# A change to a kernel

A Trainium2 kernel in Tile. Each change is traced through the code before it is run; then its result is given, and at the end why.

## The inputs

From the reference program:

~~~python
D_MODEL = 1024
BATCH = 1
SEQ = 1024
DEPTH = 1
GRID_W = 64
CTX_LEN = 256
S5_WIDTH = 512
S5_GROUP_CH = 16
S5_GROUPS = S5_WIDTH // S5_GROUP_CH
S5_STATE = 64
DT_MIN = 1e-3
DT_MAX = 1e-1
CONV_WIDTH = 512
CONV_K = 3
N_EXPERT_GROUPS = 4
EXPERTS_PER_GROUP = 8
N_EXPERTS = N_EXPERT_GROUPS * EXPERTS_PER_GROUP
EXPERT_FF = 512
TOP_K_IN_GROUP = 2
EXPERT_BLOCK = 128
IN_PROJ_WIDTH = S5_WIDTH + 3 * CONV_WIDTH + 2 * D_MODEL
ALPHA = (2.0 * DEPTH) ** 0.25
BETA = (8.0 * DEPTH) ** -0.25
LN_EPS = 1e-6
POS_BASE = 10000.0
kernel_name = 'hybrid_s5_shortconv_hmoe_prefix_block'
~~~

The reference program's inputs, by name, type and shape:

~~~text
x: float32 [1, 1024, 1024]
c: float32 [1, 1024]
ctx: float32 [1, 256, 1024]
c_ctx: float32 [1024]
w_ada: float32 [1, 1024, 6144]
b_ada: float32 [1, 6144]
w_in: float32 [1, 1024, 4096]
s5_log_dt_f: float32 [1, 32]
s5_a_re_f: float32 [1, 32, 64]
s5_a_im_f: float32 [1, 32, 64]
s5_b_re_f: float32 [1, 32, 64, 16]
s5_b_im_f: float32 [1, 32, 64, 16]
s5_c_re_f: float32 [1, 32, 16, 64]
s5_c_im_f: float32 [1, 32, 16, 64]
s5_log_dt_b: float32 [1, 32]
s5_a_re_b: float32 [1, 32, 64]
s5_a_im_b: float32 [1, 32, 64]
s5_b_re_b: float32 [1, 32, 64, 16]
s5_b_im_b: float32 [1, 32, 64, 16]
s5_c_re_b: float32 [1, 32, 16, 64]
s5_c_im_b: float32 [1, 32, 16, 64]
s5_d: float32 [1, 32, 16]
s5_w_glu_val: float32 [1, 512, 1024]
s5_w_glu_gate: float32 [1, 512, 1024]
conv_w: float32 [1, 3, 512]
conv_w_out: float32 [1, 512, 1024]
w_o: float32 [1, 1024, 1024]
ln1_g: float32 [1, 1024]
ln1_b: float32 [1, 1024]
router_w_group: float32 [1, 1024, 4]
router_b_group: float32 [1, 4]
router_w_expert: float32 [1, 1024, 32]
router_b_expert: float32 [1, 32]
exp_w_gate: float32 [1, 32, 1024, 512]
exp_w_up: float32 [1, 32, 1024, 512]
exp_w_down: float32 [1, 32, 512, 1024]
ln2_g: float32 [1, 1024]
ln2_b: float32 [1, 1024]
~~~

## The kernel

This version passes the check below. Parts that the changes do not touch are left out, as marked.

~~~python
import math
from itertools import count
from contextlib import ExitStack
import concourse.bass as bass
import concourse.tile as tile
from concourse import mybir
from concourse.masks import make_identity
from concourse._compat import with_exitstack
F32 = mybir.dt.float32
F32R = mybir.dt.float32r
BF16 = mybir.dt.bfloat16
I32 = mybir.dt.int32
AF = mybir.ActivationFunctionType
ALU = mybir.AluOpType
AX = mybir.AxisListType
PSUM = bass.MemoryType.PSUM
DRAM = bass.MemoryType.DRAM
P = 128
T = 1024
D = 1024
NT = T // P
NK = D // P
NE = 32
FF = 512
NPAIR = 16
CH = 8
NJ = T // CH
NJC = 32
ALPHA = 2.0 ** 0.25
EPS = 1e-6
SLOTS = 128
NB = 8
BIG = 128.0
HUGE = 1e30
MAGIC = 12582912.0
# ... lines 36 to 43 left out
def block_kernel(ctx: ExitStack, tc: tile.TileContext, I, out):
    nc = tc.nc
    V, S, G, PE = nc.vector, nc.scalar, nc.gpsimd, nc.tensor
    def pool(stack, name, bufs=1, **kw):
        return stack.enter_context(tc.tile_pool(name=name, bufs=bufs, reuse_waits="tile", **kw))
# ... lines 49 to 51 left out
    def dram(name, shape, dtype=F32):
        return scratch.tile(shape, dtype, tag=name, name=name)
    def sb(pl, name, shape, dtype=F32, **kw):
        return pl.tile(shape, dtype, tag=kw.pop("tag", name), name=name, **kw)
# ... lines 56 to 65 left out
    ident = sb(const, "ident", [P, P])
# ... lines 67 to 75 left out
    S.activation(sc, sc, AF.Silu)
    def split(hi, lo, src, eng=None):
        S.activation(hi, src, AF.Copy)
        (eng or V).tensor_tensor(lo, src, hi.bitcast(F32), op=ALU.subtract)
    def mm3(ps, a, b, first, last):
        PE.matmul(ps, a[0], b[0], start=first, stop=False)
        PE.matmul(ps, a[0], b[1], start=False, stop=False)
        PE.matmul(ps, a[1], b[0], start=False, stop=last)
    def warm(ps, us):
        for _ in range(round(us / 0.425)):
            PE.matmul(ps[:, 0:256], ident, ident.unsqueeze(1).to_broadcast([P, 2, P]), start=True, stop=True)
    def ln_stats(pl, src):
        st = sb(pl, "st", [P, 2, 6])
        V.bn_stats(st[:, 0, :], src[:, 0:512])
        V.bn_stats(st[:, 1, :], src[:, 512:1024])
        mv = sb(pl, "mv", [P, 2])
        V.bn_aggr(mv, st)
        ve = sb(pl, "ve", [P, 1])
        V.tensor_scalar(ve, mv[:, 1:2], EPS, None, op0=ALU.add)
        rs = sb(pl, "rs", [P, 1])
        G.tensor_tensor(rs, ve, neghalf, op=ALU.pow)
        return mv[:, 0:1], rs
# ... lines 98 to 116 left out
    MARK = object()
    def prep_small(sp, sa, sbm):
        sh = [P, 2, NPAIR]
        def t(name):
            return sb(sp, name, sh, bufs=1)
        are, aim = sa[:, 0:2, :], sa[:, 2:4, :]
# ... lines 123 to 237 left out
        def bro(ap):
            return ap.unsqueeze(3).to_broadcast([P, 2, NPAIR, 16])
# ... lines 240 to 254 left out
    GN, DN = 6, 4
    RW, XT, XN, MR = {}, {}, {}, {}
    SEQ = [0, 1, 2, ("c", 0), ("c", 1), 3, 4, 5, 6, 7]
    def load_x(x):
        if x < len(SEQ):
            k = SEQ[x]
            XT[x] = sb(lp, "xt", [P, D], bufs=4)
            ld(XT[x], I["x"][k] if type(k) is int else I["ctx"][k[1]])
    def load_g(g):
        RW["g", g] = sb(rawp, "raw", [P, 2, NK, P], bufs=GN)
        ld(RW["g", g], I["w_ada"][2 * g:2 * g + 2].rearrange("n p k c -> p n k c"))
    def load_d(d):
        RW["d", d] = sb(rawp, "rawd", [P, NK, P], bufs=DN)
        ld(RW["d", d], I["w_ada"][2 * GN + d])
    def load_u(i):
        RW["u", i] = sb(ep, "raw", [P, 2, 512], bufs=2)
        ld(RW["u", i], I["w_u"][i])
    mt_ps = sb(ps1, "mt", [P, 16, 2])
    ROW = {}
    def ada_pe(g):
        w = RW.pop(("g", g))
        pr = sb(ps1, "pu", [P, 512], bufs=2)
        for k in range(NK):
            PE.matmul(pr[0:2, 0:256], sc[:, k, :], w[:, :, k, :], start=(k == 0), stop=(k == NK - 1))
        ROW[g] = sb(rawp, "row", [2, 256], bufs=3)
        S.activation(ROW[g], pr[0:2, 0:256], AF.Copy)
        if g:
            ada_tp(g - 1)
    def ada_tp(g):
        for z in range(2):
            PE.transpose(mt_ps[:, 2 * g + z, :], ROW[g][:, z * P:(z + 1) * P], ident[0:2, 0:2])
    def ada_dve(d):
        w = RW.pop(("d", d))
        acc = sb(rawp, "acc", [P, 2, P], bufs=DN)
        for k in range(NK):
            for v in range(2):
                if k == 0:
                    V.tensor_scalar(acc[:, v], w[:, 0, :], sc[:, 0, v:v + 1], None, op0=ALU.mult)
                else:
                    V.scalar_tensor_tensor(acc[:, v], w[:, k, :], sc[:, k, v:v + 1], acc[:, v], op0=ALU.mult, op1=ALU.add)
                yield
        ACC.append(acc)
    def ada_sum(d):
        for v in range(2):
            PE.matmul(mt_ps[:, 2 * GN + d, v:v + 1], ACC[d][:, v], ones, start=True, stop=True)
    ACC = []
    PP = {}
    def pos_pe(x):
        if x < len(SEQ) and type(SEQ[x]) is int:
            PP[x] = sb(ps1, "pp", [P, 512], bufs=2)
            PE.matmul(PP[x], sel[:, SEQ[x], :], cemb, start=True, stop=True)
    def pos_pool(x):
        if x < len(SEQ) and type(SEQ[x]) is int:
            G.tensor_tensor(XT[x][:, 0:512], XT[x][:, 0:512], posr, op=ALU.add)
    def ln_a(x):
        if x >= len(SEQ):
            return
        xt = XT[x]
        if x in PP:
            V.tensor_add(xt[:, 512:1024], xt[:, 512:1024], PP.pop(x))
            ld(xs_d[SEQ[x]], xt)
        MR[x] = ln_stats(lp, xt)
    def ln_n(x):
        if x < len(SEQ):
            XN[x] = sb(lp, "xn", [P, D], bufs=3)
            V.tensor_scalar(XN[x], XT.pop(x), *MR.pop(x), op0=ALU.subtract, op1=ALU.mult)
    TM = {}
    TP = {}
    def ln_p(x):
        if x < len(SEQ):
            xn = XN.pop(x)
            for q in range(2):
                TP[x, q] = sb(ps1, "tp", [P, 4, P], bufs=3)
                if q == 0 and x in (0, 2, 5):
                    warm(TP[x, q].rearrange("p a b -> p (a b)"), (0.85, 0, 2.1, 0, 0, 1.3)[x])
                for z in range(4):
                    PE.transpose(TP[x, q][:, z, :], xn[:, (4 * q + z) * P:(4 * q + z + 1) * P], ident)
    def ln_m(x):
        if x < len(SEQ):
            which = 0 if type(SEQ[x]) is int else 1
            for q in range(2):
                pt = TP.pop((x, q))
                TM[x, q] = sb(lp, "tm", [P, 4, P], bufs=3)
                for z in range(4):
                    c = 4 * q + z
                    S.activation(TM[x, q][:, z, :], pt[:, z, :], AF.Identity,
                                 scale=modT[:, 8 + c, which:which + 1], bias=modT[:, c, which:which + 1])
    def ln_t(x):
        ln_p(x)
        ln_m(x)
    def ln_h(x, q, eng):
        if x >= len(SEQ):
            return
        k = SEQ[x]
        off = k * P if type(k) is int else CO + k[1] * P
        tm = TM.pop((x, q))
        a, b = hh[:, 4 * q:4 * q + 4, off:off + P], hl[:, 4 * q:4 * q + 4, off:off + P]
        V.tensor_copy(a, tm)
        eng.tensor_tensor(b, tm, a.bitcast(F32), op=ALU.subtract)
    wuh = sb(wup, "wuh", [P, NK, 512], F32R)
    wul = sb(wup, "wul", [P, NK, 512], F32R)
    def split_u(i, eng):
        split(wuh[:, 2 * i:2 * i + 2], wul[:, 2 * i:2 * i + 2], RW.pop(("u", i)), eng)
    def gemm_x(i, mid=None):
        pu = sb(ps1, "pu", [P, 512], bufs=2)
        if mid:
            warm(pu, 1.3)
        for k in range(NK):
            if mid and k == 4:
                mid()
            mm3(pu, (hh[:, k, i * P:(i + 1) * P], hl[:, k, i * P:(i + 1) * P]), (wuh[:, k, :], wul[:, k, :]), k == 0, k == NK - 1)
        S.activation(uj[:, :, i, :], pu.rearrange("p (g c) -> p g c", c=16), AF.Copy)
    UT, UC = {}, {}
    def ctx_gemm(m):
        pu = sb(ps1, "pu", [P, 512], bufs=2)
        for k in range(NK):
            mm3(pu[:, 0:256], (wuh[:, k, m * P:(m + 1) * P], wul[:, k, m * P:(m + 1) * P]),
                (hh[:, k, CO:T], hl[:, k, CO:T]), k == 0, k == NK - 1)
        UT[m] = sb(lp, "ut", [P, 256])
        S.activation(UT[m], pu[:, 0:256], AF.Copy)
    def ctx_t1(m):
        UC[m] = ucj[m % 2]
        for q in range(2):
            pt = sb(ps1, "tp", [P, 4, P], bufs=3)
            for z in range(4):
                s_ = 4 * q + z
                PE.transpose(pt[0:NJC, z, :], UT[m][:, s_ * NJC:(s_ + 1) * NJC], ident)
            V.tensor_copy(UC[m][:, :, 4 * q:4 * q + 4, :].rearrange("p g s c -> p s g c"),
                          pt[0:NJC].rearrange("p s (g c) -> p s g c", c=16))
    def ctx_t2(m):
        pt = sb(ps1, "tp", [P, 512], bufs=3)
        for z in range(8):
            PE.transpose(pt[:, z * NJC:(z + 1) * NJC], UC[m][:, z].rearrange("p s c -> p (s c)"), ident[0:NJC, 0:NJC])
        split(uch[:, 8 * m:8 * m + 8], ucl[:, 8 * m:8 * m + 8], pt[:, 0:256].rearrange("p (a b) -> p a b", a=8))
    UNITS = [("m", 0), ("m", 1), ("m", 2)]
# ... lines 390 to 392 left out
    COL = {"z": 0, "b": 4, "c": 8, "m": 12}
    UW, WS = {}, {}
    def load_unit(i):
        if i < len(UNITS):
            UW[i] = sb(rawq, "raw", [P, NK, P])
            ld(UW[i], I["w_r"][COL[UNITS[i][0]] + UNITS[i][1]])
    def split_unit(i, eng=G):
        if i < len(UNITS):
            WS[i] = sb(wq, "wh", [P, NK, P], F32R), sb(wq, "wl", [P, NK, P], F32R)
            split(*WS[i], UW.pop(i), eng)
    CO = T - 2 * P
    small = prep_small(lp, sa, sbm)
    def chain(*gens):
        for g in gens:
            yield from g
    def run(g):
        for _ in g:
            pass
    def weave2(*gens):
        live = list(gens)
        while live:
            for g in list(live):
                if next(g, live) is live:
                    live.remove(g)
# ... lines 417 to 437 left out
    def take(g, n):
        for _ in range(n):
            if next(g, MARK) is MARK:
                return
            yield
# ... lines 443 to 476 left out
    hl = sb(hp, "hl", [P, NK, T], F32R)
# ... lines 478 to 503 left out
        for _ in take(small, (12, 0, 1, 1, 1, 1, 1, 2, 40, 0)[x]):
# ... lines 505 to 523 left out
    def half_mm(i, n):
        pg = sb(psg, f"g{n}", [P, 512])
        wh, wl = WS[i]
        for k in range(NK):
            mm3(pg, (wh[:, k, :], wl[:, k, :]), (hh[:, k, n * 512:(n + 1) * 512], hl[:, k, n * 512:(n + 1) * 512]),
                k == 0, k == NK - 1)
        if n:
            del WS[i]
        return pg
    CV = {}
    def post(i, n, pg):
# ... lines 535 to 544 left out
        elif kind == "c":
            v = CV[m][0]
            V.tensor_mul(v[:, c], pg, v[:, c])
            if n:
# ... lines 549 to 552 left out
                L = T - P
                def edge(t_, t0):
                    return t_[:, t0 * P:(t0 + 1) * P].rearrange("p (r j) -> p r j", j=8)
# ... lines 556 to 564 left out
    DF = []
    def later(dst, src):
        DF.append((dst, src))
    def flush():
        for dst, src in DF:
            ld(dst, src)
        DF.clear()
    def half(before=(), after=()):
# ... lines 573 to 595 left out
    QN = 4
    full = [P, QN, CH, 16]
# ... lines 598 to 603 left out
        def pw(r):
            return tab[:, d, r, sl, lo:lo + CH].unsqueeze(3).to_broadcast(full)
        def mt(ap):
            return ap[:, sl].unsqueeze(2).to_broadcast(full)
# ... lines 608 to 639 left out
        rr = []
# ... lines 641 to 662 left out
            rh, rl = (sb(sk, f"r{x}{d}", [P, QN, 2, P], F32R) for x in "hl")
# ... lines 664 to 669 left out
        kh, kl = (sb(sk, f"k{x}", [32, QN, 272], F32R) for x in "hl")
# ... lines 671 to 673 left out
    def prep_m(q):
        for s in range(CH):
            ld(w_d[q][:, :, s * 16:(s + 1) * 16, 256:384].rearrange("n g c x -> (n g) c x"),
               k_d[q].rearrange("n q (h c) x -> (n q h) c x", h=2)[:, :, (8 - s) * 16:(16 - s) * 16])
        yield
    AR = {}
    def ada_to(raw, pl):
        AR["raw"], AR["pl"] = raw, pl
    BR = {}
# ... lines 683 to 687 left out
            BR[q // 2] = [sb(AR["pl"], "br", [1, 2 * P])]
# ... lines 689 to 691 left out
            acc = sb(AR["pl"], "acc", [P, P])
# ... lines 693 to 697 left out
            BR[q // 2].append(sb(AR["pl"], "mr", [1, 2 * P]))
# ... lines 699 to 710 left out
    AQ = []
    def ada_start():
        g_ = next(aq, None)
        if g_ is not None:
            AQ.append(g_)
            next(g_)
    def ada_slot(more, lag=0):
        while len(AC) > lag:
            next(AC.pop(0), None)
        if AQ:
            AC.append(AQ.pop(0))
            next(AC[-1])
        if more:
            ada_start()
    AC = []
    ada_to((rawq, "raw"), acp)
    HP = 20
    before, after = [[] for _ in range(HP + 8)], [[] for _ in range(HP + 8)]
# ... lines 729 to 755 left out
    WT, UP, VJ = {}, {}, {}
    def in_w(pr):
        if pr < NPAIR:
            WT[pr] = sb(s5w, "w", [P, 2, 2, 384], F32R, bufs=3)
            for n in range(2):
                ld(WT[pr][:, n].bitcast(F32), w_d[pr // 4][n, 2 * (pr % 4):2 * (pr % 4) + 2].rearrange("g s c -> s g c"))
    def in_a(pr, pt):
        for h in range(2):
            g = 2 * pr + h
            PE.transpose(pt[:, h * P:(h + 1) * P], uj[:, g].rearrange("p s c -> p (s c)"), ident)
        uh, ul = sb(s5w, "uh", [P, 2, P], F32R), sb(s5w, "ul", [P, 2, P], F32R)
        split(uh, ul, pt[:, 0:256].rearrange("p (a b) -> p a b", a=2))
        UP[pr] = uh, ul
    def in_b(pr):
# ... lines 770 to 788 left out
    def in_c(pr, pt):
# ... lines 790 to 792 left out
        for dr in range(4):
            PE.transpose(pv[:, dr, :], vj[:, dr].rearrange("p a b -> p (a b)"), ident)
        for dr in range(4):
            PE.transpose(pc[:, dr, :], vjc[:, dr].rearrange("p a b -> p (a b)"), ident[0:NJC, 0:NJC])
        for d in range(2):
            for src, dst, n in ((pv, vs, NJ), (pc, vc, NJC)):
                s_ = src[:, 2 * d:2 * d + 2, :]
                o_ = dst[:, 1:n + 1, :].rearrange("p j (d r q) -> p d r q j", d=2, r=2)[:, d, :, pr, :]
                if n == NJ:
# ... lines 802 to 804 left out
    def scan_step(buf, i):
        cur, new = (buf[:, i + x, :].rearrange("p (d r q) -> p d r q", d=2, r=2) for x in range(2))
        t = [sb(s5w, f"sa{d}", [P, 2, 2, NPAIR], bufs=2) for d in range(2)]
        for d in range(2):
            V.tensor_tensor(t[d], cur[:, d].unsqueeze(2).to_broadcast([P, 2, 2, NPAIR]), kc[:, d], op=ALU.mult)
        for r in range(2):
            for d in range(2):
                V.tensor_tensor(new[:, d], new[:, d], t[d][:, r], op=ALU.add)
# ... lines 813 to 820 left out
        pt = sb(pst, "t", [P, 512])
# ... lines 822 to 831 left out
    def scans():
        for i in range(NJC):
            scan_step(vc, i)
            yield
        V.tensor_copy(vs[:, 0, :], vc[:, NJC, :])
        yield
        for i in range(NJ):
            scan_step(vs, i)
            yield
    sc_ = scans()
    def steps(n):
        for _ in range(n):
            next(sc_, None)
        yield
# ... lines 846 to 856 left out
    RS = {}
    def ro_w(pr):
        if pr < NPAIR:
            for h in range(2):
                s_ = slice(64 * h, 64 * h + 64)
                for n in range(2):
                    ld(rpad[pr % 2][s_, n, :, h * P:(h + 1) * P].bitcast(F32), r_d[n, pr, s_])
    def ro_a(pr):
        if pr < NPAIR:
            sh_, sl_ = RS[pr] = sb(rp, "ssh", [P, 4, P], F32R), sb(rp, "ssl", [P, 4, P], F32R)
            for d in range(2):
                src = vs[:, 0:NJ, :].rearrange("p j (d r q) -> p d r q j", d=2, r=2)[:, d, :, pr, :]
                if d == 1:
                    src = src[:, :, ::-1]
                split(sh_[:, 2 * d:2 * d + 2], sl_[:, 2 * d:2 * d + 2], src, V if d and pr > 12 else G)
        yield
    def ro_b(pr):
        r = rpad[pr % 2]
        sh_, sl_ = RS.pop(pr)
        py = sb(pst, "t", [P, 512])[:, 0:256]
        warm(py, {0: 1.7, 9: 1.3, 12: 1.3, 13: 4.0, 15: 0.85}.get(pr, 0))
        for dr in range(4):
            mm3(py, (sh_[:, dr, :], sl_[:, dr, :]), (r[:, 0, dr, :], r[:, 1, dr, :]), dr == 0, dr == 3)
# ... lines 880 to 905 left out
    gts = ExitStack()
    gt = pool(gts, "gt", 2, side="right")
    ph4 = ExitStack()
    ga = pool(ph4, "ga", 3, side="right")
# ... lines 910 to 917 left out
    def ya_t(m):
        for q in range(2):
            pt = sb(pst, "t", [P, 4, P])
            for z in range(4):
                PE.transpose(pt[:, z, :], ys[:, m, 4 * q + z, :], ident)
            split(yh[:, m, q * 512:(q + 1) * 512], yl[:, m, q * 512:(q + 1) * 512], pt.rearrange("p a b -> p (a b)"))
    WN = ("w_cout", "w_gate", "w_val")
    GR, WG, SG, PS = {}, {}, {}, {}
    def glu_load(m, xs=(1, 2, 0)):
        for x in xs if m < NK else ():
            GR[m, x] = sb(ga, "gr", [P, 4, P])
            ld(GR[m, x], I[WN[x]][m])
    def glu_split(m, xs=(1, 2, 0), eng=V):
        for x in xs if m < NK else ():
            WG[m, x] = sb(gw if x else gw2, f"wh{x}", [P, 4, P], F32R), sb(gw if x else gw2, f"wl{x}", [P, 4, P], F32R)
            split(*WG[m, x], GR.pop((m, x)), eng)
    def vb_load(i):
        GR["v", i] = sb(ga, "gr", [P, 512])
        ld(GR["v", i], vb_d[i // 2, :, (i % 2) * 512:(i % 2 + 1) * 512])
    def vb_split(i, eng):
        m, c = i // 2, slice((i % 2) * 512, (i % 2 + 1) * 512)
        split(vh[:, m, c], vl[:, m, c], GR.pop(("v", i)), eng)
    def sig_load(m, n):
        if m < NK:
            SG[m, n] = sb(gt, "sga", [P, 512]), sb(gt, "sgb", [P, 512])
            for t_, r in zip(SG[m, n], (m, 8 + m)):
                ld(t_, sig_d[r, :, n * 512:(n + 1) * 512])
    def glu_mm(m, n, x, ks=range(4)):
        if ks[0] == 0:
            PS[m, n, x] = sb(psA, ("po", "pg")[x], [P, 512]) if x < 2 else sb(pst, "t", [P, 512])
        a, b = WG[m, x]
        rh, rl = (yh, yl) if x else (vh, vl)
        c = slice(n * 512, (n + 1) * 512)
        for k in ks:
            mm3(PS[m, n, x], (a[:, k, :], b[:, k, :]), (rh[:, k, c], rl[:, k, c]), k == 0, k == 3)
    def glu_post(m, n):
        sga, sgb = SG.pop((m, n))
        po, pg, pv = (PS.pop((m, n, x)) for x in range(3))
        sgm = sb(gt, "sgm", [P, 512])
        S.activation(sgm, pg, AF.Sigmoid)
        V.tensor_mul(sgm, sgm, sga)
        V.tensor_mul(sgb, po, sgb)
        V.tensor_mul(sga, pv, sgm)
        V.tensor_add(sga, sga, sgb)
        for z in range(4):
            split(MG[4 * n + z][:, 0, m, :], MG[4 * n + z][:, 1, m, :], sga[:, z * P:(z + 1) * P])
    VO = [0, 2, 4, 6, 1, 3, 5, 7]
    vl_ = iter(VO)
    def vb_step(i, eng):
        vb_split(VO[i], eng)
        x = next(vl_, None)
        if x is not None:
            vb_load(x)
    glu_load(0, (0,))
# ... lines 972 to 1022 left out
    MG = [sb(bigp, "raw", [P, 2, NK, P], F32R) for _ in range(NT)]
# ... lines 1024 to 1027 left out
    for m in range(NK):
# ... lines 1029 to 1033 left out
        for n in range(2):
# ... lines 1035 to 1044 left out
            if m == 4 and n == 0:
                OW = [sb(hia, "hi", [P, D]) for _ in range(3)]
# ... lines 1047 to 1055 left out
    op = pool(ph5, "wo", side="right")
    q1 = pool(ph5, "rq", side="right")
    def granule(x, dtype=F32R):
        a, b = (hip if x < NK - 3 else hia, lop) if x < NK else (hi2, lo2)
        return sb(a, "hi", [P, D], dtype), sb(b, "lo", [P, D], dtype)
# ... lines 1061 to 1065 left out
    WO = [None] * NK
    def wo_hi(i):
        WO[i] = granule(i)
        S.activation(WO[i][0], OW[i], AF.Copy)
    def wo_lo(i, eng):
        eng.tensor_tensor(WO[i][1], OW[i], WO[i][0].bitcast(F32), op=ALU.subtract)
# ... lines 1072 to 1078 left out
    psb = pool(ph5, "psb", 2, space=PSUM)
    lg = sb(q1, "lg", [P, NT, 36])
    NX = 3
    ld(xgs[0], mod_d[0].partition_broadcast(P))
    TT, X1, H2, XA_ = {}, {}, {}, {}
    def load_xa(i):
        XA_[i] = sb(gt, "sga", [P, 512]), sb(gt, "sgb", [P, 512])
        for n in range(2):
            ld(XA_[i][n], xs_d[i, :, n * 512:(n + 1) * 512])
# ... lines 1088 to 1091 left out
    bc = {}
    for n, nm in ((1, "sh2"), (2, "sc2")):
        bc[nm] = sb(op, nm, [P, D])
        ld(bc[nm], mod_d[n].partition_broadcast(P))
    V.tensor_scalar(bc["sc2"], bc["sc2"], 1.0, None, op0=ALU.add)
    rw = sb(op, "rw", [P, NK, 36])
    ld(rw, I["w_rt"])
    rb = sb(op, "rb", [P, 36])
    ld(rb, I["b_rt"].partition_broadcast(P))
    ii = sb(o2, "ht", [P, NK, P], bufs=1)[:, 0:2].rearrange("p a b -> p (a b)").bitcast(I32)
    G.iota(ii, [[1, 2 * P]], base=0, channel_multiplier=0)
    V.tensor_copy(iota, ii)
    V.tensor_copy(iotab, ii)
    i128 = sb(q1, "i128", [P, 8])
    V.tensor_scalar(i128, iota[:, 0:8], -BIG, None, op0=ALU.add)
    io8 = iota[:, 0:8]
    pid = nbm
    G.iota(pid, [[0, 1]], base=0, channel_multiplier=1)
    pidf = sb(q1, "pidf", [P, 1])
    V.tensor_copy(pidf, pid)
    lt = sb(q1, "lt", [P, P], BF16)
    V.tensor_scalar(lt, iota[:, 0:P], pidf, None, op0=ALU.is_gt)
    onb = sb(q1, "onb", [P, P], BF16)
    V.memset(onb, 1.0)
    mb = sb(q1, "mb", [P, NT, NE], BF16)
    V.tensor_scalar(vals[:, :, :, 0].rearrange("p a b -> p (a b)"), pidf.to_broadcast([P, 2 * NT]), 1.0, None, op0=ALU.add)
    V.tensor_copy(vals[:, :, :, 1], iota[:, 0:NT].unsqueeze(2).to_broadcast([P, NT, 2]))
    V.tensor_copy(vals[:, :, :, 2], iota[:, 0:2].unsqueeze(1).to_broadcast([P, NT, 2]))
    def pick(pl, i):
        rr = sb(pl, "rr", [P, 2, 6, NE], BF16, bufs=3)
        return rr, V.tensor_tensor(rr, k2[:, i].unsqueeze(2).to_broadcast([P, 2, 6, NE]),
                                   vals[:, i].unsqueeze(3).to_broadcast([P, 2, 6, NE]), op=ALU.mult)
    WB = []
    def place(pl, i, b0, rr, ps):
        oa = sb(pl, "oa", [P, 2, 2 * P], BF16, bufs=3)
        if b0:
            yield V.scalar_tensor_tensor(oa, iota.unsqueeze(1).to_broadcast([P, 2, 2 * P]), float(SLOTS * b0),
                                         rank[:, i].unsqueeze(2).to_broadcast([P, 2, 2 * P]), op0=ALU.add, op1=ALU.is_equal)
        else:
            for x in range(2):
                yield V.tensor_scalar(oa[:, x], iotab, rank[:, i, x:x + 1], None, op0=ALU.is_equal)
        if not b0:
            warm(WB[0], 0.85)
        place_pe(i, oa, rr, ps)
    def place_pe(i, oa, rr, ps):
        for x in range(2):
            for b in range(2):
                PE.matmul(ps[b], oa[:, x, b * P:(b + 1) * P], rr[:, x].rearrange("p f e -> p (f e)"),
                          start=(i == 0 and x == 0 and b == 0), stop=(i == NT - 1 and x == 1 and b == 1))
    def decode(pl, ps, out, ints):
        us = []
        for b in range(2):
            v = ps[b].rearrange("p (f e) -> p f e", f=6)
            u = sb(pl, f"u{b}", [P, 6, NE], bufs=1) if pl else sb(gt, "sgm", [P, 6, NE])
            us.append(u)
            V.tensor_copy(u[:, 0:2], v[:, 0:2])
            V.scalar_tensor_tensor(u[:, 0], u[:, 1], float(P), u[:, 0], op0=ALU.mult, op1=ALU.add)
            for dst in (out, ints)[::-1] if ints is not None else (out,):
                V.tensor_scalar(dst[:, b, :, 0], u[:, 0], -1.0, None, op0=ALU.add)
            yield
        for b, u in enumerate(us):
            V.tensor_copy(u[:, 2:6], ps[b].rearrange("p (f e) -> p f e", f=6)[:, 2:6])
            V.scalar_tensor_tensor(u[:, 2], u[:, 2], float(T), u[:, 0], op0=ALU.mult, op1=ALU.add)
            for dst in (out, ints) if ints is not None else (out,):
                V.tensor_scalar(dst[:, b, :, 1], u[:, 2], -1.0, None, op0=ALU.add)
            V.tensor_tensor(u[:, 3], u[:, 3], u[:, 4], op=ALU.add)
            V.tensor_tensor(out[:, b, :, 2], u[:, 3], u[:, 5], op=ALU.add)
    misc = sb(ps5, "misc", [P, 512])
    tabs = sb(ps5, "tabs", [P, 512])
    tabp = [tabs[:, b * 192:(b + 1) * 192] for b in range(2)]
    STOP = object()
    def route(i0, n):
        def t(name, *w):
            return sb(q1, name, [P, 4] + list(w))[:, 0:n]
        def bro(ap, w):
            return ap.to_broadcast([P, n, w])
        def first_max(src, w, mx, oh, after=()):
            io = i128[:, 0:w].unsqueeze(1).to_broadcast([P, n, w])
            tmp, idx = t(f"tmp{w}", w), t(f"idx{w}", 1)
            yield V.tensor_reduce(mx, src, axis=AX.X, op=ALU.max)
            yield V.tensor_tensor(tmp, src, bro(mx, w), op=ALU.is_equal)
            yield from after
            yield V.scalar_tensor_tensor(tmp, tmp, -BIG, io8[:, 0:w].unsqueeze(1).to_broadcast([P, n, w]), op0=ALU.mult, op1=ALU.add)
            yield V.tensor_reduce(idx, tmp, axis=AX.X, op=ALU.min)
            yield V.tensor_tensor(oh, io, bro(idx, w), op=ALU.is_equal)
# ... lines 1177 to 1180 left out
        def group_gap():
            yield V.tensor_tensor(ge, gl, bro(gm, 4), op=ALU.subtract)
            S.activation(ge, ge, AF.Exp)
        def expert_gap():
            yield V.tensor_tensor(w1[:, :, 0:1], m2, m1, op=ALU.subtract)
            S.activation(w1[:, :, 1:2], w1[:, :, 0:1], AF.Exp)
        def weights():
            yield V.memset(w1[:, :, 0:1], 1.0)
            yield V.tensor_reduce(gs, ge, axis=AX.X, op=ALU.add)
            yield V.tensor_reduce(rs, w1, axis=AX.X, op=ALU.add)
            yield V.tensor_tensor(rs, rs, gs, op=ALU.mult)
            yield V.reciprocal(rs, rs)
            yield V.tensor_tensor(w1, w1, bro(rs, 2), op=ALU.mult)
            yield V.tensor_copy(vals[:, ts, :, 3], w1)
            yield V.tensor_tensor(w2, w1, vals[:, ts, :, 3], op=ALU.subtract)
            yield V.tensor_copy(vals[:, ts, :, 4], w2)
            yield V.tensor_tensor(vals[:, ts, :, 5], w2, vals[:, ts, :, 4], op=ALU.subtract)
        pr = misc[:, 128:128 + 4 * NE].rearrange("p (n e) -> p n e", e=NE)
        def choose():
            yield from first_max(gl, 4, gm, go, group_gap())
            k2r = sb(gt, "sgm", [P, n, 2, NE])
            es4 = k2r[:, :, 0, :].rearrange("p n (g e) -> p n g e", g=4)
            es, e2 = t("es", 8), t("e2", 8)
# ... lines 1204 to 1221 left out
    def tables(i0, n):
        for i in range(i0, i0 + n):
            rr, op_ = pick(q1, i)
            yield op_
            yield from place(q1, i, 0, rr, tabp)
    def affine(dst, src, mu, rs, gain, bias, eng):
        V.scalar_tensor_tensor(dst, src, mu, gain, op0=ALU.subtract, op1=ALU.mult)
        if eng is V:
            V.scalar_tensor_tensor(dst, dst, rs, bias, op0=ALU.mult, op1=ALU.add)
        else:
            S.activation(dst, dst, AF.Copy, scale=rs)
            G.tensor_tensor(dst, dst, bias, op=ALU.add)
    def gemm_o(i, mid=()):
        mid = dict(mid)
        pm = [sb(psb, f"pm{n}", [P, 512]) for n in range(2)]
        for k, n in [(k, n) for k in range(NK) for n in range(2)] if i < NT - 1 else [(k, n) for n in range(2) for k in range(NK)]:
# ... lines 1238 to 1240 left out
            if i == k == n == 0:
                warm(pm[0], 1.3)
                PE.matmul(pm[0], a[0], b[0], start=True, stop=False)
                warm(pm[1], 1.7)
                PE.matmul(pm[0], a[0], b[1], start=False, stop=False)
                PE.matmul(pm[0], a[1], b[0], start=False, stop=False)
            else:
                mm3(pm[n], a, b, k == 0, k == NK - 1)
        return pm
    def stats(src, out, st=None, fill=()):
        if st is None:
            st = sb(o2, "st", [P, 2, 6], bufs=4)
            for n in range(2):
                V.bn_stats(st[:, n, :], src[:, n * 512:(n + 1) * 512])
                yield
        mv = sb(o2, "mv", [P, 2], bufs=4)
# ... lines 1257 to 1263 left out
        for _ in range(4):
            next(fill, None) if fill else None
        out.extend((mv[:, 0:1], rs))
    def affine_h(dst, src, mu, rs, gain, bias):
        a, b = slice(0, 640), slice(640, 1024)
        for c in (b, a):
            V.scalar_tensor_tensor(dst[:, c], src[:, c], mu, gain[:, c], op0=ALU.subtract, op1=ALU.mult)
        S.activation(dst[:, b], dst[:, b], AF.Copy, scale=rs)
        G.tensor_tensor(dst[:, b], dst[:, b], bias[:, b], op=ALU.add)
        V.scalar_tensor_tensor(dst[:, a], dst[:, a], rs, bias[:, a], op0=ALU.mult, op1=ALU.add)
# ... lines 1274 to 1283 left out
        yield from stats(tt, o, fill=fill)
# ... lines 1285 to 1288 left out
    def stage_b(i, fill=()):
        x1 = X1.pop(i)
        o = []
        yield from stats(x1, o, fill=fill)
        h2 = H2[i] = sb(o2, "h2", [P, D])
        if i < 6:
            affine(h2, x1, *o, bc["sc2"], bc["sh2"], V)
        else:
            affine_h(h2, x1, *o, bc["sc2"], bc["sh2"])
        yield
        ld(h2_d[i * P:(i + 1) * P, :], h2)
# ... lines 1300 to 1311 left out
        for _ in stats(tt, o, st, fill):
# ... lines 1313 to 1318 left out
        for _ in stats(x1, o, fill=fill):
# ... lines 1320 to 1323 left out
    HT = {}
    def stage_c1(i):
        ht = HT[i] = sb(o2, "ht", [P, NK, P], bufs=1)
        h2 = H2.pop(i)
        for q in range(2):
            pt = sb(ps5, "tp", [P, 4, P], bufs=2)
            for z in range(4):
                PE.transpose(pt[:, z, :], h2[:, (4 * q + z) * P:(4 * q + z + 1) * P], ident)
            S.activation(ht[:, 4 * q:4 * q + 4], pt, AF.Copy)
    def stage_c2(i):
        ht = HT.pop(i)
        pl = PL[i] = misc[:, 36 * (i % 3):36 * (i % 3) + 36]
        for k in range(NK):
            PE.matmul(pl, ht[:, k, :], rw[:, k, :], start=(k == 0), stop=(k == NK - 1))
    def logits(i, pl):
        V.tensor_add(lg[:, i, :], pl, rb)
        yield
    def weave(main, side, lead=0):
        for _ in range(lead):
            next(main, None)
        live = [main, side]
        while live:
            for g in list(live):
                if next(g, live) is live:
                    live.remove(g)
    POOL_LO = ()
    RAW = {}
# ... lines 1351 to 1355 left out
    XL = []
    def dma_w():
        x = next(ahead, None)
        if x is not None:
            RAW[x] = sb(bigp, "raw", [P, 2 * D])
            ld(RAW[x], I["w_exp"][seq[x[0]], x[1]])
# ... lines 1362 to 1369 left out
    GR = []
    SP = {}
    gi = count(NK)
    def first_hi(x):
        i, n = divmod(x, 2)
        GR.append(granule(x))
        S.activation(GR[x][0], RAW[0, i][:, n * D:(n + 1) * D], AF.Copy)
    def first_lo(x, eng):
        i, n = divmod(x, 2)
        eng.tensor_tensor(GR[x][1], RAW[0, i][:, n * D:(n + 1) * D], GR[x][0].bitcast(F32), op=ALU.subtract)
        SP[0, i, n] = GR[x]
    def gather(xg, e, b):
        if e < NE:
            G.indirect_dma_start(out=xg, out_offset=None, in_=h2_d,
                                 in_offset=bass.IndirectOffsetOnAxis(ap=tbi[:, b, seq[e], 0:1], axis=0),
                                 bounds_check=T - 1, oob_is_err=False)
    PM = {}
    none = iter(())
    PL = {}
    def until_stop(g):
        for x in g:
            if x is STOP:
                return
            yield x
    def run(g):
        for _ in g:
            pass
    def take_lo(xs, eng):
        for x in xs:
            first_lo(x, eng)
            if x % 2:
                del RAW[0, x // 2]
                dma_w()
    (r0, w0), (r1, w1), (r2, w2) = route(0, 4), route(4, 3), route(7, 1)
    def held_logits():
        yield from logits(6, PL[6])
# ... lines 1406 to 1428 left out
    WB.append(sb(psb, "pm0", [P, 512]))
    warm(WB[0], 1.3)
    stage_c1(6)
    stage_c2(6)
    warm(WB[0], 5.5)
    stage_ab(7, fill)
    G.memset(xgs[0], 0.0)
# ... lines 1436 to 1438 left out
    stage_c2(7)
    warm(WB[0], 0.85)
    weave2(fill, tables(0, 4))
    run(until_stop(r1))
    run(logits(7, PL[7]))
    warm(WB[0], 1.7)
    weave2(until_stop(r2), chain(r1, w1, tables(4, 3), w2))
    run(until_stop(r2))
    warm(WB[0], 0.85)
    for x in range(5, 8):
        first_hi(x)
    rr7 = pick(q1, 7)[0]
    run(r2)
    run(place(q1, 7, 0, rr7, tabp))
    dec = decode(None, tabp, tbf, tbi)
    next(dec)
    gather(xgs[0], 0, 0)
# ... lines 1456 to 1469 left out
    mo = ExitStack()
    psm = pool(mo, "psm", space=PSUM)
    xgp = pool(mo, "xg", side="right")
    ws_ = ExitStack()
    wk = pool(ws_, "wk", side="right")
    hi2, lo2 = pool(mo, "hi2", 2), pool(mo, "lo2", 2)
    xos = [sb(xgp, f"xo{i}", [P, D]) for i in range(2)]
    xgs += [sb(xgp, f"xg{i}", [P, D]) for i in range(1, NX)]
    def spl(e, i, parts=(0, 1), refill=True):
        if e >= NE:
            return
        for n in parts:
            a, b = granule(next(gi) % (NK + 2))
            split(a, b, RAW[e, i][:, n * D:(n + 1) * D], G if (i, n) in POOL_LO else V)
            SP[e, i, n] = (a, b)
        if 1 in parts:
            del RAW[e, i]
            if refill:
                dma_w()
    def piece(e, i, k, n):
        z, w = n * k // D, n * k % D
        return tuple(t_[:, w:w + n] for t_ in SP[e, i, z])
    def xhalf(xg, q, nm="x"):
        x = q if nm == "x" else 0
        xh, xl = sb(wk, f"{nm}h{x}", [P, 4, P], F32R), sb(wk, f"{nm}l{x}", [P, 4, P], F32R)
        pt = sb(psm, "tp", [P, 4, P], bufs=2)
        for z in range(4):
            PE.transpose(pt[:, z, :], xg[:, (4 * q + z) * P:(4 * q + z + 1) * P], ident)
        split(xh, xl, pt)
        return xh, xl
    def part(e, q, o, xs, ps_):
        for z in range(4):
            mm3(ps_, (xs[0][:, z, :], xs[1][:, z, :]), piece(e, 2 * q + o, z, FF), q == 0 and z == 0, q == 1 and z == 3)
    def act(pgu, nm="sg"):
        sg = sb(wk, nm, [P, FF])
        S.activation(sg, pgu[0], AF.Silu)
        V.tensor_mul(sg, sg, pgu[1])
        return sg
    def hsplit(hf, a="hh", b="hl"):
        a, b = sb(wk, a, [P, 4, P], F32R), sb(wk, b, [P, 4, P], F32R)
        pt = sb(psm, "tp", [P, 4, P], bufs=2)
        for k in range(4):
            PE.transpose(pt[:, k, :], hf[:, k * P:(k + 1) * P], ident)
        split(a, b, pt)
        return a, b
    def down(e, hs, py):
        for k in range(4):
            w = piece(e, 4 + k // 2, k % 2, D)
            for n in range(2):
                c = slice(n * 512, (n + 1) * 512)
                mm3(py[n], (hs[0][:, k, :], hs[1][:, k, :]), (w[0][:, c], w[1][:, c]), k == 0, k == 3)
    def weigh(py, e, b):
        yt = sb(wk, "yt", [P, D])
        for n in range(2):
            c = slice(n * 512, (n + 1) * 512)
            V.scalar_tensor_tensor(yt[:, c], py[n], tbf[:, b, seq[e], 2:3], g2[:, c], op0=ALU.mult, op1=ALU.mult)
        return yt
    def emit(py, e, b):
        scatter(weigh(py, e, b), e, b)
    def scatter(yt, e, b):
        G.indirect_dma_start(out=y_d, out_offset=bass.IndirectOffsetOnAxis(ap=tbi[:, b, seq[e], 1:2], axis=0),
                             in_=yt, in_offset=None, bounds_check=2 * T - 1, oob_is_err=False)
    def over(e, q, banks):
        if q == 0:
            warm(banks[0], 1.3)
        xs = xhalf(xos[e % 2], q, "o")
        for o in range(2):
            part(e, q, o, xs, banks[o])
    full = xgs[0][:, 0:NB * NE * 3].rearrange("p (b e f) -> p b e f", b=NB, e=NE)
    def more(e, wf, banks, banks2):
        sh = sb(wk, "shift", [P, NB - 2, 3])
        V.tensor_copy(tbf[:, 1, seq[e], :], full[:, 2, seq[e], :])
        V.tensor_copy(tbi[:, 1, seq[e], :], full[:, 2, seq[e], :])
        V.tensor_copy(sh[:, 0:NB - 3], full[:, 3:NB, seq[e], :])
        V.tensor_copy(full[:, 2:NB - 1, seq[e], :], sh[:, 0:NB - 3])
        gather(xos[0], e, 1)
        def tr(src, nm, n):
            o = sb(wk, nm, [P, 4, P])
            pt = sb(psm, "tp", [P, 4, P], bufs=2)
            for z in range(4):
                PE.transpose(pt[:, z, :], src[:, (4 * n + z) * P:(4 * n + z + 1) * P], ident)
            S.activation(o, pt, AF.Copy)
            return o
        for q in range(2):
            xt = tr(xos[0], "xf", q)
            for o in range(2):
                for z in range(4):
                    PE.matmul(banks[o], xt[:, z, :], wf[2 * (2 * q + o) + z // 2][:, (z % 2) * FF:(z % 2 + 1) * FF],
                              start=(q == 0 and z == 0), stop=(q == 1 and z == 3))
        ht = tr(act(banks, "so"), "xf", 0)
        for k in range(4):
            for n in range(2):
                PE.matmul(banks2[n], ht[:, k, :], wf[8 + k][:, n * 512:(n + 1) * 512],
                          start=(k == 0), stop=(k == 3))
        emit(banks2, e, 1)
    NBV = {}
    def get_nb(e):
        if e not in NBV:
            NBV[e] = load_nb(e)
        return NBV[e]
    def load_pair(e):
        return nc.values_load(nbp[0:1, e:e + 1], min_val=0, max_val=NB)
    def load_nb(e):
        return nc.values_load(nbi[0:1, seq[e]:seq[e] + 1] if type(e) is int else e[0:1, :], min_val=0, max_val=NB)
    GU = [[sb(psm, f"{x}{i}", [P, FF]) for x in "gu"] for i in range(2)]
    ybank = [sb(psm, f"y{n}", [P, 512]) for n in range(2)]
    warm(ybank[0], 4.7)
    XA = xhalf(xgs[0], 0)
    take_lo((2, 3), V)
    XB = xhalf(xgs[0], 1)
    for e in range(1, NX):
        G.memset(xgs[e], 0.0)
        gather(xgs[e], e, 0)
    for o in range(2):
        part(0, 0, o, XA, GU[0][o])
    for x in xos:
        G.memset(x, 0.0)
    take_lo((4, 5), V)
    for e in range(2):
        nb = get_nb(e)
        with tc.If(nb > 1):
            gather(xos[e], e, 1)
    take_lo((6, 7), V)
    gather(xgs[0], NX, 0)
    zt = sb(wk, "yt", [P, D])
    G.memset(zt, 0.0)
    scatter(zt, NE - 1, 0)
    nb = get_nb(0)
    with tc.If(nb > 1):
        over(0, 0, GU[1])
    spl(1, 0)
    YT = []
    def overflow(wf):
        tp = [GU[1][0][:, b * 192:(b + 1) * 192] for b in range(2)]
        for b0 in range(2, NB, 2):
            for i in range(NT):
                rr, _ = pick(wk, i)
                for _ in place(wk, i, b0, rr, tp):
                    pass
            for _ in decode(wk, tp, full[:, b0:b0 + 2], None):
                pass
        for e in range(NE):
            nb = load_nb(e)
            with tc.If(nb > 2):
                for i in range(12):
                    ld(wf[i], I["w_exp"][seq[e], i // 2, :, (i % 2) * D:(i % 2 + 1) * D])
                with tc.For_i(2, nb, 1):
                    more(e, wf, GU[0], GU[1])
    def y_load(i):
        for n, y in enumerate(YT[i]):
            ld(y, y_d[n * T + i * P:n * T + (i + 1) * P, :])
    def y_raw():
        y = sb(bigp, "raw", [P, 2, D])
        YT.append((y[:, 0], y[:, 1]))
    for e in range(NE):
        nxt = e + 1 < NE
        A, B = GU[e % 2], GU[(e + 1) % 2]
        part(e, 1, 0, XB, A[0])
        if nxt:
            XA = xhalf(xgs[(e + 1) % NX], 0)
        part(e, 1, 1, XB, A[1])
        spl(e + 1, 1)
        with tc.If(get_nb(e) > 1):
            over(e, 1, B)
            sgo = act(B, "so")
        if not nxt:
            spl(e, 4)
            spl(e, 5)
        sg = act(A)
        if nxt:
            spl(e, 4)
        if nxt:
            part(e + 1, 0, 0, XA, B[0])
        hs = hsplit(sg)
        if e + 2 < NE:
            with tc.If(get_nb(e + 2) > 1):
                gather(xos[e % 2], e + 2, 1)
        if nxt:
            spl(e, 5)
            XB = xhalf(xgs[(e + 1) % NX], 1)
            gather(xgs[(e + 1) % NX], e + 1 + NX, 0)
            part(e + 1, 0, 1, XA, B[1])
        with tc.If((load_pair(e) if nxt else get_nb(e)) > 1):
            with tc.If(get_nb(e) > 1):
                h_ = hsplit(sgo, "oh0", "ol0")
                banks = [sb(psm, "tp", [P, 512], bufs=2) for _ in range(2)]
                down(e, h_, banks)
                emit(banks, e, 1)
            if nxt:
                with tc.If(get_nb(e + 1) > 1):
                    over(e + 1, 0, A)
        if not nxt:
            down(e, hs, ybank)
            wf = sum([list(granule(next(gi) % (NK + 2), F32)) for _ in range(6)], [])
            with tc.If(load_nb(nbm) > 2):
                overflow(wf)
            for _ in range(3):
                y_raw()
            YT += [wf[2 * i:2 * i + 2] for i in range(5)]
            for i in range(NT):
                y_load(i)
            tk = sb(wk, "tk", [P, NT])
            V.scalar_tensor_tensor(tk, iota[:, 0:NT], -float(P), tbf[:, 0, seq[e], 0:1].to_broadcast([P, NT]), op0=ALU.mult, op1=ALU.add)
            oh = xgs[2]
            for i in range(NT):
                V.tensor_scalar(oh[:, i * P:(i + 1) * P], iota[:, 0:P], tk[:, i:i + 1], None, op0=ALU.is_equal)
        if nxt:
            down(e, hs, ybank)
        spl(e + 1, 2)
        spl(e + 1, 3)
        if nxt:
            emit(ybank, e, 0)
        spl(e + 2, 0)
    def y_add(i):
        if i < NT:
            for eng, c in ((G, slice(0, YC)), (V, slice(YC, D))):
                eng.tensor_tensor(YT[i][0][:, c], YT[i][0][:, c], YT[i][1][:, c], op=ALU.add)
    def y_sum(i):
        if i < NT:
            V.scalar_tensor_tensor(XL[i // 2][:, i % 2], XL[i // 2][:, i % 2], ALPHA, YT[i][0], op0=ALU.mult, op1=ALU.add)
    banks = [GU[0], GU[1], [sb(psm, "tp", [P, 512], bufs=2) for _ in range(2)], ybank]
    def y_pe(i, first):
        for n in range(2) if i < NT else ():
            c = slice(n * 512, (n + 1) * 512)
            a, b = (oh[:, i * P:(i + 1) * P], yt[:, c]) if first else (ident, XL[i // 2][:, i % 2, c])
            PE.matmul(banks[i % 4][n], a, b, start=first, stop=not first)
    YC = 640
    yt = weigh(ybank, NE - 1, 0)
# ... lines 1698 to 1704 left out
    def bias(i):
        G.tensor_tensor(YT[i][0], YT[i][0], XL[4][:, 1], op=ALU.add)
        ld(out[i], YT[i][0])
    for i in range(NT):
        ps_ = banks[i % 4]
        st = sb(wk, "st", [P, 2, 6], bufs=2)
        for n in range(2):
            V.bn_stats(st[:, n, :], ps_[n])
        mv, ve, rs = sb(wk, "mv", [P, 2], bufs=2), sb(wk, "ve", [P, 1], bufs=2), sb(wk, "rs", [P, 1], bufs=2)
        V.bn_aggr(mv, st)
        V.tensor_scalar(ve, mv[:, 1:2], EPS, None, op0=ALU.add)
# ... lines 1716 to 1736 left out
def _layout(inputs):
# ... lines 1738 to 1750 left out
    def hn(a):
        return a.reshape((NPAIR, P) + a.shape[2:]).swapaxes(0, 1)
    a = []
    for nm in ("s5_a_re", "s5_a_im"):
        a += [hn(f[f"{nm}_{d}"][0]) for d in "fb"]
    a += [hn(np.repeat(f[f"s5_log_dt_{d}"][0][:, None], 64, 1)) for d in "fb"]
    o["s5_a"] = c(np.stack(a, 1))
# ... lines 1758 to 1785 left out
def _build(nc, arrays):
    I = {n: nc.dram_tensor(f"in_{n}", a.shape, mybir.dt.from_np(a.dtype), kind="ExternalInput").ap()
         for n, a in arrays.items()}
    out = nc.dram_tensor("out_0", (NT, P, D), F32, kind="ExternalOutput").ap()
    with tile.TileContext(nc) as tc:
        block_kernel(tc, I, out)
def kernel(**inputs):
    import numpy as np
    import concourse.bacc as _bacc
    from concourse.bass_utils import run_bass_kernel_spmd as _run
    arrays = _layout(inputs)
    nc = _bacc.Bacc("TRN2", target_bir_lowering=False, num_devices=1)
    _build(nc, arrays)
    r = _run(nc, [{f"in_{n}": a for n, a in arrays.items()}], core_ids=[0])
    o = r.results[0]["out_0"]
    return np.ascontiguousarray(o.transpose(1, 0, 2)).reshape(1, T, D)
~~~

## The check

Each version is built for the chip and then run in the instruction-level simulator with its race detector on. The run must end, and the outputs must be finite and agree with the reference within bounds. A version can fail by a data race, a semaphore race, a deadlock, NaN or inf, wrong values, a read of memory that it has not written, or a refusal by the build. The simulator fills memory that was never written with NaN and refuses most reads of bytes that still belong to an earlier tile. Tile gives a tile its slot at its first write; tiles of one tag take their slots in the order in which the code first writes them, while other ready work may be reordered; a deadlock over slots is found when the kernel is built. The race detector takes semaphore waits and drains, with what follows from them, as order. Queue order serves between TensorE's matmuls and transposes, except in the row-tile case below; on another engine it does not order a compute instruction's write after an earlier compute instruction's read, whatever the distance. It also counts as data races, when nothing orders them, two engines on one PSUM bank and 32-partition quadrant, reads included; two matmuls from different row tiles of one tiling mode into one bank and quadrant; and two Pool instructions in which different Q7 cores both read or both write the same 16 partitions, the cores being counted from each operand's start partition. A wait on an engine's compute instruction covers its earlier compute instructions. Most reads of SBUF or PSUM bytes last written under another tensor's name are refused, padding included.

## Change 1, to the kernel above

~~~diff
--- before.py
+++ after.py
@@ -1118,12 +1118,12 @@
     V.tensor_copy(vals[:, :, :, 1], iota[:, 0:NT].unsqueeze(2).to_broadcast([P, NT, 2]))
     V.tensor_copy(vals[:, :, :, 2], iota[:, 0:2].unsqueeze(1).to_broadcast([P, NT, 2]))
     def pick(pl, i):
-        rr = sb(pl, "rr", [P, 2, 6, NE], BF16, bufs=3)
+        rr = sb(pl, "rr", [P, 2, 6, NE], BF16, bufs=3) if pl is q1 else pl
         return rr, V.tensor_tensor(rr, k2[:, i].unsqueeze(2).to_broadcast([P, 2, 6, NE]),
                                    vals[:, i].unsqueeze(3).to_broadcast([P, 2, 6, NE]), op=ALU.mult)
     WB = []
     def place(pl, i, b0, rr, ps):
-        oa = sb(pl, "oa", [P, 2, 2 * P], BF16, bufs=3)
+        oa = sb(pl, "oa", [P, 2, 2 * P], BF16, bufs=3) if pl is q1 else pl
         if b0:
             yield V.scalar_tensor_tensor(oa, iota.unsqueeze(1).to_broadcast([P, 2, 2 * P]), float(SLOTS * b0),
                                          rank[:, i].unsqueeze(2).to_broadcast([P, 2, 2 * P]), op0=ALU.add, op1=ALU.is_equal)
@@ -1142,7 +1142,7 @@
         us = []
         for b in range(2):
             v = ps[b].rearrange("p (f e) -> p f e", f=6)
-            u = sb(pl, f"u{b}", [P, 6, NE], bufs=1) if pl else sb(gt, "sgm", [P, 6, NE])
+            u = pl[b] if pl else sb(gt, "sgm", [P, 6, NE])
             us.append(u)
             V.tensor_copy(u[:, 0:2], v[:, 0:2])
             V.scalar_tensor_tensor(u[:, 0], u[:, 1], float(P), u[:, 0], op0=ALU.mult, op1=ALU.add)
@@ -1489,9 +1489,8 @@
     def piece(e, i, k, n):
         z, w = n * k // D, n * k % D
         return tuple(t_[:, w:w + n] for t_ in SP[e, i, z])
-    def xhalf(xg, q, nm="x"):
-        x = q if nm == "x" else 0
-        xh, xl = sb(wk, f"{nm}h{x}", [P, 4, P], F32R), sb(wk, f"{nm}l{x}", [P, 4, P], F32R)
+    def xhalf(xg, q):
+        xh, xl = sb(wk, f"xh{q}", [P, 4, P], F32R), sb(wk, f"xl{q}", [P, 4, P], F32R)
         pt = sb(psm, "tp", [P, 4, P], bufs=2)
         for z in range(4):
             PE.transpose(pt[:, z, :], xg[:, (4 * q + z) * P:(4 * q + z + 1) * P], ident)
@@ -1529,12 +1528,16 @@
     def scatter(yt, e, b):
         G.indirect_dma_start(out=y_d, out_offset=bass.IndirectOffsetOnAxis(ap=tbi[:, b, seq[e], 1:2], axis=0),
                              in_=yt, in_offset=None, bounds_check=2 * T - 1, oob_is_err=False)
+    XO = [[sb(wk, f"o{x}{q}", [P, 4, P], F32R) for x in "hl"] for q in range(2)]
+    def over_x(e):
+        for q in range(2):
+            pt = sb(psm, "tp", [P, 4, P], bufs=2)
+            for z in range(4):
+                PE.transpose(pt[:, z, :], xos[e % 2][:, (4 * q + z) * P:(4 * q + z + 1) * P], ident)
+            split(*XO[q], pt)
     def over(e, q, banks):
-        if q == 0:
-            warm(banks[0], 1.3)
-        xs = xhalf(xos[e % 2], q, "o")
         for o in range(2):
-            part(e, q, o, xs, banks[o])
+            part(e, q, o, XO[q], banks[o])
     full = xgs[0][:, 0:NB * NE * 3].rearrange("p (b e f) -> p b e f", b=NB, e=NE)
     def more(e, wf, banks, banks2):
         sh = sb(wk, "shift", [P, NB - 2, 3])
@@ -1543,20 +1546,20 @@
         V.tensor_copy(sh[:, 0:NB - 3], full[:, 3:NB, seq[e], :])
         V.tensor_copy(full[:, 2:NB - 1, seq[e], :], sh[:, 0:NB - 3])
         gather(xos[0], e, 1)
-        def tr(src, nm, n):
-            o = sb(wk, nm, [P, 4, P])
+        def tr(src, n):
+            o = sb(wk, "oh0", [P, 4, P], F32R).bitcast(F32)
             pt = sb(psm, "tp", [P, 4, P], bufs=2)
             for z in range(4):
                 PE.transpose(pt[:, z, :], src[:, (4 * n + z) * P:(4 * n + z + 1) * P], ident)
             S.activation(o, pt, AF.Copy)
             return o
         for q in range(2):
-            xt = tr(xos[0], "xf", q)
+            xt = tr(xos[0], q)
             for o in range(2):
                 for z in range(4):
                     PE.matmul(banks[o], xt[:, z, :], wf[2 * (2 * q + o) + z // 2][:, (z % 2) * FF:(z % 2 + 1) * FF],
                               start=(q == 0 and z == 0), stop=(q == 1 and z == 3))
-        ht = tr(act(banks, "so"), "xf", 0)
+        ht = tr(act(banks, "so"), 0)
         for k in range(4):
             for n in range(2):
                 PE.matmul(banks2[n], ht[:, k, :], wf[8 + k][:, n * 512:(n + 1) * 512],
@@ -1596,17 +1599,22 @@
     scatter(zt, NE - 1, 0)
     nb = get_nb(0)
     with tc.If(nb > 1):
+        over_x(0)
         over(0, 0, GU[1])
     spl(1, 0)
     YT = []
     def overflow(wf):
         tp = [GU[1][0][:, b * 192:(b + 1) * 192] for b in range(2)]
+        cv = xos[1]
+        u6 = [cv[:, b * 192:(b + 1) * 192].rearrange("p (f e) -> p f e", f=6) for b in range(2)]
+        rr = cv[:, 384:576].bitcast(BF16).rearrange("p (x f e) -> p x f e", x=2, f=6)
+        oa = cv[:, 576:832].bitcast(BF16).rearrange("p (x s) -> p x s", x=2)
         for b0 in range(2, NB, 2):
             for i in range(NT):
-                rr, _ = pick(wk, i)
-                for _ in place(wk, i, b0, rr, tp):
+                pick(rr, i)
+                for _ in place(oa, i, b0, rr, tp):
                     pass
-            for _ in decode(wk, tp, full[:, b0:b0 + 2], None):
+            for _ in decode(u6, tp, full[:, b0:b0 + 2], None):
                 pass
         for e in range(NE):
             nb = load_nb(e)
@@ -1629,9 +1637,14 @@
             XA = xhalf(xgs[(e + 1) % NX], 0)
         part(e, 1, 1, XB, A[1])
         spl(e + 1, 1)
-        with tc.If(get_nb(e) > 1):
-            over(e, 1, B)
-            sgo = act(B, "so")
+        pair = load_pair(e) if nxt else get_nb(e)
+        with tc.If(pair > 1):
+            with tc.If(get_nb(e) > 1):
+                over(e, 1, B)
+                sgo = act(B, "so")
+            if nxt:
+                with tc.If(get_nb(e + 1) > 1):
+                    over_x(e + 1)
         if not nxt:
             spl(e, 4)
             spl(e, 5)
@@ -1649,7 +1662,7 @@
             XB = xhalf(xgs[(e + 1) % NX], 1)
             gather(xgs[(e + 1) % NX], e + 1 + NX, 0)
             part(e + 1, 0, 1, XA, B[1])
-        with tc.If((load_pair(e) if nxt else get_nb(e)) > 1):
+        with tc.If(pair > 1):
             with tc.If(get_nb(e) > 1):
                 h_ = hsplit(sgo, "oh0", "ol0")
                 banks = [sb(psm, "tp", [P, 512], bufs=2) for _ in range(2)]
~~~

### Trace

1. Hunks, in order.
- `pick`/`place`: when `pl` is not `q1`, `rr` and `oa` are views passed in. The `wk` tags `rr` and `oa` (3 buffers each) go.
- `decode`: `u = pl[b] if pl else ...`. The `wk` tags `u0` and `u1` go.
- `xhalf`: the `nm` argument goes; the tags are `xh{q}`, `xl{q}`.
- `XO`: four long-lived `wk` tiles, tags `oh0`, `ol0`, `oh1`, `ol1`, each [P,4,P] F32R. `over_x(e)` fills them from `xos[e % 2]` through PSUM tag `tp`. `over` now only runs matmuls on them, and its warm-up goes.
- `more`: `tr` takes tag `oh0`, viewed as F32, in place of `xf`.
- `overflow`: scratch becomes views of `xos[1]`.
- Main loop: `pair` is loaded earlier and guards two blocks; `over_x(e + 1)` joins the first of them.

2. `pick(rr, i)` and `place(oa, ...)`. Do the sizes match? `cv[:, 384:576]` is 192 fp32 words, or 384 bf16, and 2*6*32 = 384. `cv[:, 576:832]` is 256 words, or 512 bf16, and 2*256 = 512. `u6` uses words 0 to 383, as 2*192. The last word, 831, lies inside `xos[1]`, which has 1024. The bitcasts start at bytes 1536 and 2304, both 4-byte aligned. The four ranges are disjoint, so the views fit.

3. Callers in the routing part: `pick(q1, i)`, `place(q1, i, 0, rr, tabp)` and `decode(None, tabp, tbf, tbi)`. The first two take the allocating branch, and `None` takes the `gt` branch, so these are unchanged. In `overflow` the list `u6` is truthy. For `b0 = 2`, `i = 0`, Vector writes `rr` and `oa`, then TensorE reads them. At `i = 1` Vector rewrites the same single views, a write after a TensorE read on one tile, which Tile's access history orders. Only `b0 >= 2` comes here, so every element of `oa` is written by the one `scalar_tensor_tensor` before the matmul.

4. Does anyone still need `xos[1]` when `overflow` runs? `more` gathers only into `xos[0]`. The last `over_x` is for expert 31, which reads `xos[1]` at iteration 30. Iteration 31 runs `over(31, 1, B)` from `XO[1]`, not from `xos`. The last gather into `xos[1]` is for expert 31 at e = 29. The scratch use therefore comes later on the same tile and is tracked.

5. Gathers against `over_x`. At iteration 0, `over_x(1)` reads `xos[1]`, then `gather(xos[0], 2, 1)` writes the other buffer. At iteration 1, `over_x(2)` reads `xos[0]`, then the gather for 3 writes `xos[1]`. Buffer and expert match on each trip. The initial `memset` of both `xos` tiles precedes their gathers, so rows outside the bounds are defined.

6. Condition nesting. `over(e, 1, B)` and `over_x(e + 1)` both sit under `pair > 1`, with the exact count tested inside. The array behind `load_pair` is in a part left out; the old code already used it to guard both the e and the e+1 work. Within the block, `over(e, 1)` reads `XO[1]` before `over_x(e + 1)` rewrites it, and `XO[0]` was last read at the previous iteration's `over(e, 0)`. The values are in the right order.

7. Space in `wk`. Removed per partition: `xf` 2048, `rr` 3*768 = 2304, `oa` 3*1024 = 3072, `u0` and `u1` 1536, in all 8960 bytes. Added: `oh1` and `ol1`, 4096 bytes, since `oh0` and `ol0` existed. The pool shrinks, so no shortage arises here.

8. Operands. `over_x` transposes fp32 `xos` into a PSUM tile. `split` then has ScalarE write the high part and Vector subtract PSUM from an SBUF view, one PSUM tensor input only. `tr` writes the F32 view of its tile with ScalarE and TensorE reads that view. All are legal engine and memory pairs.

9. Tags. `XO` is `sb(wk, f"o{x}{q}", ...)`; for q = 0 the names are `oh0` and `ol0`, and `sb` makes the name the tag. `wk` is `pool(ws_, "wk", side="right")`, so `bufs` is 1 and each of these tags has one slot. Who else takes these tags? The unchanged line `h_ = hsplit(sgo, "oh0", "ol0")` allocates a new tile under each at every iteration, and `tr` takes `oh0` again. Can those tiles get the slot while `XO[0]` is alive?

10. The first trips by hand. Before the loop, `over_x(0)` first writes `XO[0]`, which takes slot `oh0`; `over(0, 0, GU[1])` reads it. At e = 0, `over_x(1)` writes the same tile object again. Next in the code, the second `pair` block runs `hsplit(sgo, "oh0", "ol0")`: its `split(a, b, pt)` first writes a fresh `oh0` tile. The only slot belongs to `XO[0][0]`. Directly after, `over(1, 0, A)` reads `XO[0]` with the data from `over_x(1)`, so the old tile is needed after the new tile's first write.

11. Could the slot be released in time? A tile's release depends on all its accessors. Those of `XO[0][0]` include `over(1, 0, A)` after the `hsplit`, then `over_x(2)` at e = 1, up to `over(31, 0, ...)` at e = 30. Could the scheduler move these ahead of `hsplit`? At e = 0 both calls sit inside the same `tc.If(pair > 1)`, in sibling inner conditionals. Each is a discrete unit that outside work cannot enter, and the accessors of e = 1 to 30 lie in later blocks. `over(1, 0, A)` also writes bank set A, inside a block following the one that holds `hsplit`. The write of the new `oh0` waits for the release, and the release waits for blocks behind that write. The conditions are runtime values, so the build lays down these blocks whatever the counts turn out to be.

12. Was this cycle present before? The old `xhalf(..., "o")` made a fresh tile per call, whose last reader was the `part` calls of the same `over`. `hsplit` came after one such tile was finished and before the next was written, so the single slot rotated. The middle trip e = 15 repeats the new overlap: `over_x(16)`, then `hsplit` for 15, then `over(16, 0, A)`. At e = 31 there is no `over_x`, but the wait has already arisen at e = 0. `ol0` has the same cycle; `oh1` and `ol1` have no second user. The use in `more` comes after all reads of `XO[0]` and adds no overlap of its own.

13. Weighing. The scratch views, gathers, sizes and space close. What remains is one slot held by the persistent `XO[0]` tiles while `hsplit` needs the same tags between their write and their read. Moving ready work cannot undo it, and it comes at build time, before any value or race can show. The forecast is a slot deadlock found when the kernel is built.

Verdict before the run: it deadlocks (chance of passing: 4 in 100).

### Result

The version deadlocked.

~~~text
DeadlockException: Deadlock detected!
Tile oh0_9639 (needed by I-9638, BassTileConditionalBlock from kernel.py::1666) is waiting for a slot of tag 'oh0' (without tag= or offset=, a tile's tag is its name) of pool 'wk' (bufs=1); all of that tag's slots are held by oh0_9272.
If the tiles on a line above must be live at the same time, raise bufs= for their tag or give some of them another tag.
  line 1811, in kernel: _build(nc, arrays)
  line 1803, in _build: with tile.TileContext(nc) as tc:
~~~

## Trying a fix

Steps 9 to 11 found this: `oh0_9272` is `XO[0][0]`, and `oh0_9639` is the `hsplit` tile in the conditional of line 1666, with `bufs=1`. `ol0` repeats it. The persistent `XO` tiles need tags of their own, leaving `oh0` and `ol0` rotating for `hsplit` and `tr`.

~~~diff
--- before.py
+++ after.py
@@ -1529,5 +1529,5 @@
         G.indirect_dma_start(out=y_d, out_offset=bass.IndirectOffsetOnAxis(ap=tbi[:, b, seq[e], 1:2], axis=0),
                              in_=yt, in_offset=None, bounds_check=2 * T - 1, oob_is_err=False)
-    XO = [[sb(wk, f"o{x}{q}", [P, 4, P], F32R) for x in "hl"] for q in range(2)]
+    XO = [[sb(wk, f"xo{x}{q}", [P, 4, P], F32R) for x in "hl"] for q in range(2)]
     def over_x(e):
         for q in range(2):
~~~

The four `XO` tiles now have private slots, while each `hsplit` tile ends with `down` and `tr` follows the last one. `wk` gains 4096 bytes over the failing version; of the 8960 bytes removed, 8192 are spent, so it stays 768 below the version that passed. The remaining risk is a fault hidden behind the build failure, in the early `pair` blocks or the `xos[1]` views. Both trace cleanly, so a pass is likely. Chance of passing: 86 in 100.

The patched version passed the check.

The pass confirms that with separate tags the build lays out every slot, and that neither the new `pair` blocks nor the `xos[1]` views hid a fault that the check finds; the patched version was not run on a chip. The patch cures the fault for the check by removing the shared slot. It adds no order and gives up no part of the change; within `wk` it spends 4096 bytes more than the failing version.

## Why change 1 failed

The rule, that all tiles of one tag share its slots and that `bufs=1` gives one, is in the message and in the `pool` helper's default. It decides the case because a kept tile has readers still to come when the next tile of its tag is first written.

On a chip. The build stops while the instructions are being ordered, so no program exists and nothing reaches a chip.

The trace in hindsight. The forecast was right, and steps 9 to 11 decided it. One side remark is false: step 8 has Vector subtract PSUM from an SBUF view, while `split` computes `src` minus `hi`, the SBUF view subtracted from PSUM. Its point, one PSUM tensor input only, stands, and the forecast does not rest on the direction. Step 12 names a second cycle on `ol0`; the message reports only `oh0`, and the one rename separates both pairs. Step 6 rested on the left-out array behind `load_pair`.

To carry over. When a change turns per-call tiles into tiles kept across a loop, list every other allocation that produces the same tag, computed names included, and check whether any is first written while the kept tile still has readers or writers to come. Where one is, the tag needs a slot for each tile that is live at the same time, or the kept tile needs a tag of its own.
